# A change to a kernel

A Trainium2 kernel in Tile. Each change is traced through the code before it is run; then its result is given, and at the end why.

## The inputs

From the reference program:

~~~python
D_MODEL = 1024
BATCH = 1
SEQ = 1024
DEPTH = 1
DEC_BATCH = 1
DEC_SEQ = 1024
PAST_LEN = 128
ATT_HEADS = 8
HEAD_DIM = 64
ATT_WIDTH = ATT_HEADS * HEAD_DIM
SSM_WIDTH = D_MODEL - ATT_WIDTH
SSM_GROUP_CH = 16
SSM_GROUPS = SSM_WIDTH // SSM_GROUP_CH
SSM_STATE = 64
MIX_WIDTH = ATT_WIDTH + SSM_WIDTH
IN_COLS = 3 * ATT_WIDTH + SSM_WIDTH
D_FF = 4 * D_MODEL
PLE_DIM = 256
NUM_BUCKETS = 32
REL_MAX_DISTANCE = 1024
DIL_WINDOWS = (128, 512, 2048)
DIL_RATES = (1, 4, 16)
DT_MIN = 0.001
DT_MAX = 0.1
RMS_EPS = 1e-6
NEG_INF = -1e30
kernel_name = 'hybrid_s5_dilated_attention_encoder'
_first_inputs = setup_inputs
_narrow_inputs = setup_inputs
~~~

The reference program's inputs, by name, type and shape:

~~~text
x_prompt: float32 [1, 1024, 1024]
x_sample: float32 [1, 1024, 1024]
p_prompt: float32 [1, 1, 1024, 256]
p_sample: float32 [1, 1, 1024, 256]
rel_bias: float32 [32, 8]
g_mix: float32 [1, 1024]
w_in: float32 [1, 1024, 2048]
ssm_a_re: float32 [1, 2, 32, 64]
ssm_a_im: float32 [1, 2, 32, 64]
ssm_log_dt: float32 [1, 2, 32]
ssm_b_re: float32 [1, 2, 32, 64, 16]
ssm_b_im: float32 [1, 2, 32, 64, 16]
ssm_c_re: float32 [1, 2, 32, 16, 64]
ssm_c_im: float32 [1, 2, 32, 16, 64]
ssm_d: float32 [1, 32, 16]
w_glu: float32 [1, 512, 512]
b_glu: float32 [1, 512]
g_att_out: float32 [1, 512]
g_ssm_out: float32 [1, 512]
w_out: float32 [1, 1024, 1024]
g_mlp: float32 [1, 1024]
w_mlp1: float32 [1, 1024, 4096]
w_mlp2: float32 [1, 4096, 1024]
g_ple: float32 [1, 1024]
w_ple_gate: float32 [1, 1024, 1024]
w_ple_proj: float32 [1, 256, 1024]
g_final: float32 [1024]
~~~

## The kernel

This version passes the check below. Parts that the changes do not touch are left out, as marked.

~~~python
import math
from contextlib import ExitStack
import concourse.bass as bass
import concourse.tile as tile
from concourse import mybir
from concourse._compat import with_exitstack
from concourse.masks import make_identity
F32 = mybir.dt.float32
F32R = mybir.dt.float32r
BF16 = mybir.dt.bfloat16
I32 = mybir.dt.int32
AF = mybir.ActivationFunctionType
ALU = mybir.AluOpType
PSUM = bass.MemoryType.PSUM
P = 128
S = 1024
D = 1024
NG = 32
NCK = 128
NEG = -1e30
def exp_accurate(nc, pool, out, z, n):
    MAGIC = 12582912.0
    k = pool.tile([P, n], F32, tag="ex_k", name="ex_k")
    r = pool.tile([P, n], F32, tag="ex_r", name="ex_r")
    q = pool.tile([P, n], F32, tag="ex_q", name="ex_q")
    ki = pool.tile([P, n], I32, tag="ex_i", name="ex_i")
# ... lines 27 to 38 left out
def cmul(eng, o_re, o_im, a_re, a_im, b_re, b_im, t1, t2):
    eng.tensor_tensor(t1, a_re, b_re, op=ALU.mult)
    eng.tensor_tensor(t2, a_im, b_im, op=ALU.mult)
    eng.tensor_tensor(o_re, t1, t2, op=ALU.subtract)
    eng.tensor_tensor(t1, a_re, b_im, op=ALU.mult)
    eng.tensor_tensor(t2, a_im, b_re, op=ALU.mult)
    eng.tensor_tensor(o_im, t1, t2, op=ALU.add)
def ssm_params(nc, c, pool, ps, ident, a_re, a_im, log_dt, b_re, b_im, c_re, c_im, d, mask16):
    v = nc.vector
    W = NG
    def t(name, shape=None):
        return pool.tile([P] + (shape or [W]), F32, tag=name, name=name)
    def keep(name, shape):
        return c.tile([P] + shape, F32, tag=name, name=name)
# ... lines 53 to 56 left out
    pst = ps.tile([P, 4, P], F32, tag="gp", name="p_ps")
    for i in range(2):
        nc.tensor.transpose(pst[:, i], raw[:, i], ident)
    are = t("p_are")
    aim = t("p_aim")
# ... lines 62 to 79 left out
    MAGIC = 12582912.0
# ... lines 81 to 85 left out
    PI = 3.1415925
# ... lines 87 to 100 left out
        def b(x):
            return x[:, k:k + 1].to_broadcast([P, k, W])
# ... lines 103 to 138 left out
    def b8(x):
        return x.unsqueeze(2).to_broadcast([P, W, 8])
# ... lines 141 to 157 left out
class Ssm:
    def __init__(self, nc, tabs, pool, ps, pk, ident, b_re, b_im, c_re, c_im, d, mask16, u_scr, y_scr):
        self.nc, self.tabs, self.pool, self.ps, self.pk, self.ident = nc, tabs, pool, ps, pk, ident
        self.io = (b_re, b_im, c_re, c_im, d)
        self.mask16, self.u_scr, self.y_scr = mask16, u_scr, y_scr
        self.st = {}
    def t(self, name, shape, tag=None, bufs=1):
        return self.pool.tile([P] + shape, F32, tag=tag or name, name=name, bufs=bufs)
    def tables(self, b):
        t, g0 = self.t, 4 * b
        low, high = (x[:, :, g0:g0 + 4] for x in self.tabs[0:2])
        ec, es = t("s_ec", [4, 8, 16]), t("s_es", [4, 8, 16])
        y = t("s_y1", [2, 4, 8, 16], "s_r0")
        sh = [P, 4, 8, 16]
        h = [high[:, i].unsqueeze(3).to_broadcast(sh) for i in range(2)]
        w = [low[:, i].unsqueeze(2).to_broadcast(sh) for i in range(2)]
        cmul(self.nc.gpsimd, ec, es, h[0], h[1], w[0], w[1], y[:, 0], y[:, 1])
        self.st["e", b] = tuple(x.rearrange("p g h l -> p g (h l)") for x in (ec, es))
    def inputs(self, b):
        nc, t, v, g0 = self.nc, self.t, self.nc.vector, 4 * b
        b_re, b_im = self.io[0:2]
        _, _, _, _, pwt_re, pwt_im, _, fre, fim = self.tabs
        braw = t("s_braw", [2, 4, 16])
        for i, x in enumerate((b_re, b_im)):
            for dr in range(2):
                nc.sync.dma_start(out=braw[64 * dr:64 * dr + 64, i], in_=x[dr, g0:g0 + 4].rearrange("g n h -> n g h"))
        u = t("s_u", [4, 256], bufs=2)
        nc.sync.dma_start(out=u, in_=self.u_scr[g0:g0 + 4].rearrange("g s h q c -> (s h) g (q c)"))
        bb = t("s_bb", [2, 4, 16])
        x1, x2 = t("s_x1", [4, 16]), t("s_x2", [4, 16])
        fr = fre[:, g0:g0 + 4].unsqueeze(2).to_broadcast([P, 4, 16])
        fi = fim[:, g0:g0 + 4].unsqueeze(2).to_broadcast([P, 4, 16])
        cmul(v, bb[:, 0], bb[:, 1], fr, fi, braw[:, 0], braw[:, 1], x1, x2)
        bz = t("s_bz", [2, 2, 4, 16])
        v.memset(bz, 0.0)
        v.tensor_copy(bz[0:64, 0], bb[0:64])
        v.tensor_copy(bz[64:128, 1], bb[64:128])
        wt = t("s_wt", [2, 4, 8, 16])
        w1 = t("s_w1", [4, 8, 16], "s_w")
        sh = [P, 4, 8, 16]
        qre = pwt_re[:, g0:g0 + 4].unsqueeze(3).to_broadcast(sh)
        qim = pwt_im[:, g0:g0 + 4].unsqueeze(3).to_broadcast(sh)
        bre_ = bb[:, 0].unsqueeze(2).to_broadcast(sh)
        bim_ = bb[:, 1].unsqueeze(2).to_broadcast(sh)
        cmul(v, wt[:, 0], wt[:, 1], qre, qim, bre_, bim_, w1, wt[:, 1])
        self.st["in", b] = (u, bz, wt)
    def head(self, b):
        nc, t, v, e, g0 = self.nc, self.t, self.nc.vector, self.nc.gpsimd, 4 * b
        rho = self.tabs[6]
        u, _, wt = self.st["in", b]
        ec, es = self.st["e", b]
        w = t("s_w", [2, 4, P])
        for i in range(2):
            pw = self.ps.tile([P, 4, P], F32, tag="gp", name="s_pw")
            for g in range(4):
                nc.tensor.transpose(pw[:, g], wt[:, i, g].rearrange("p s h -> p (s h)"), self.ident)
            nc.scalar.copy(w[:, i], pw)
        r0 = t("s_r0", [8, NCK])
        nc.scalar.copy(r0.rearrange("p (g q) c -> p g (q c)", g=4),
                       rho[:, g0:g0 + 4].unsqueeze(2).to_broadcast([P, 4, 256]))
        e.memset(r0[0:64, :, 0:1], 0.0)
        e.memset(r0[64:128, :, NCK - 1:NCK], 0.0)
        bre, bim = t("s_br", [4, 256]), t("s_bi", [4, 256])
        t1, t2 = t("s_t1", [4, 256]), t("s_t2", [4, 256])
        for g in range(0, 4, 2):
            for i, dst in enumerate((bre, bim)):
                pb = self.ps.tile([P, 2, 256], F32, tag="gp", name="s_pb")
                for k in range(2):
                    nc.tensor.matmul(pb[:, k], w[:, i, g + k], u[:, g + k], start=True, stop=True)
                nc.scalar.copy(dst[:, g:g + 2], pb)
        C_, S_ = self.tb(ec), self.tb(es)
        q4 = self.q4
        v.tensor_tensor(q4(t1), q4(bre), C_, op=ALU.mult)
        v.tensor_tensor(q4(t2), q4(bim), S_, op=ALU.mult)
        v.tensor_tensor(t1, t1, t2, op=ALU.subtract)
        v.tensor_tensor(q4(t2), q4(bre), S_, op=ALU.mult)
        v.tensor_tensor(q4(bim), q4(bim), C_, op=ALU.mult)
        v.tensor_tensor(bim, bim, t2, op=ALU.add)
        def flat(x):
            return x.rearrange("p a b -> p (a b)")
        n = 8 * NCK
        for src, dst in ((t1, bre), (bim, t2)):
            sv = src.rearrange("p g (q c) -> p (g q) c", q=2)
            e.memset(sv[0:64, :, NCK - 1:NCK], 0.0)
            e.memset(sv[64:128, :, 0:1], 0.0)
            e.memset(flat(dst)[0:64, 0:1], 0.0)
            e.memset(flat(dst)[64:128, n - 1:n], 0.0)
            v.tensor_tensor_scan(flat(dst)[0:64, 1:n], flat(r0)[0:64, 1:n], flat(src)[0:64, 0:n - 1], 0.0,
                                 op0=ALU.mult, op1=ALU.add)
            v.tensor_tensor_scan(flat(dst)[64:128, 0:n - 1][:, ::-1], flat(r0)[64:128, 0:n - 1][:, ::-1],
                                 flat(src)[64:128, 1:n][:, ::-1], 0.0, op0=ALU.mult, op1=ALU.add)
        self.st["h", b] = (bre, bim, t1, t2)
    @staticmethod
    def q4(x):
        return x.rearrange("p g (q c) -> p g q c", q=2)
    @staticmethod
    def tb(x):
        return x.unsqueeze(2).to_broadcast([P, 4, 2, NCK])
    def outputs(self, b):
        nc, t, v, g0 = self.nc, self.t, self.nc.vector, 4 * b
        ps, ident = self.pk, self.ident
        _, _, c_re, c_im, d = self.io
        _, _, pv_re, pv_im, _, _, _, _, _ = self.tabs
        bz = self.st["in", b][1]
        craw = t("s_craw", [2, P], "s_a")
        v.memset(craw, 0.0)
        for i, cc in enumerate((c_re, c_im)):
            nc.sync.dma_start(out=craw[0:64, i].rearrange("p (d n) -> p d n", d=2),
                              in_=cc[:, g0:g0 + 4].rearrange("d g h n -> (g h) d n"))
        dcol = t("s_d", [4])
        nc.sync.dma_start(out=dcol[0:16], in_=d[g0:g0 + 4].rearrange("g h -> h g"))
        ct = t("s_ct", [2, 4, 16])
        pc = ps.tile([P, 4, P], F32, tag="gk", name="s_pc")
        for i in range(2):
            nc.tensor.transpose(pc[:, i], craw[:, i], ident)
        nc.scalar.copy(ct.rearrange("p a g h -> p a (g h)"), pc[:, 0:2, 0:64])
        vre, vim = t("s_vre", [4, 10, 16], bufs=2), t("s_vim", [4, 10, 16], bufs=2)
        v1 = t("s_v1", [4, 10, 16], "s_a")
        sh = [P, 4, 10, 16]
        cre = ct[:, 0].unsqueeze(2).to_broadcast(sh)
        cim = ct[:, 1].unsqueeze(2).to_broadcast(sh)
        pre = pv_re[:, g0:g0 + 4].unsqueeze(3).to_broadcast(sh)
        pim = pv_im[:, g0:g0 + 4].unsqueeze(3).to_broadcast(sh)
        v.tensor_tensor(vre, cre, pre, op=ALU.mult)
        v.tensor_tensor(v1, cim, pim, op=ALU.mult)
        v.tensor_tensor(vre, vre, v1, op=ALU.subtract)
        v.tensor_tensor(vim, cre, pim, op=ALU.mult)
        v.tensor_tensor(v1, cim, pre, op=ALU.mult)
        v.scalar_tensor_tensor(vim.rearrange("p a b c -> p (a b c)"), vim.rearrange("p a b c -> p (a b c)"), -1.0,
                               v1.rearrange("p a b c -> p (a b c)"), op0=ALU.mult, op1=ALU.subtract)
        pk = ps.tile([P, 2, P], F32, tag="gk", name="s_pk")
        for dr in range(2):
            s0 = 0 if dr == 0 else 2
            for g in range(4):
                o = pk[:, dr, 16 * g:16 * g + 16]
                nc.tensor.matmul(o, vre[:, g, s0:s0 + 8].rearrange("p s h -> p (s h)"), bz[:, dr, 0, g],
                                 start=True, stop=False)
                nc.tensor.matmul(o, vim[:, g, s0:s0 + 8].rearrange("p s h -> p (s h)"), bz[:, dr, 1, g],
                                 start=False, stop=True)
        kt = t("s_kt", [2, 176], "s_a")
        v.memset(kt, 0.0)
        nc.scalar.copy(kt[:, :, 0:64], pk[:, :, 0:64])
        kf = t("s_kf", [4, 15, 16])
        for g in range(0, 4, 2):
            pk2 = ps.tile([P, 2, 2, P], F32, tag="gk", name="s_pk2")
            for i in range(2):
                for dr in range(2):
                    nc.tensor.transpose(pk2[:, i, dr], kt[:, dr, 16 * (g + i):16 * (g + i) + P], ident)
            kff = kf[0:16, g:g + 2].rearrange("p g a b -> p g (a b)")
            nc.scalar.copy(kff[:, :, 0:128], pk2[0:16, :, 1])
            nc.scalar.copy(kff[:, :, 128:240], pk2[0:16, :, 0, 16:128])
            v.tensor_tensor(kf[0:16, g:g + 2, 7], kf[0:16, g:g + 2, 7], pk2[0:16, :, 0, 0:16], op=ALU.add)
            for i in range(2):
                v.scalar_tensor_tensor(kf[0:16, g + i, 7], self.mask16[0:16], dcol[0:16, g + i:g + i + 1],
                                       kf[0:16, g + i, 7], op0=ALU.mult, op1=ALU.add)
        self.st["out", b] = (vre, vim, kf)
    def shifts(self, b):
        vre, vim, kf = self.st["out", b]
        tt = self.t("s_t", [4, P])
        for s in range(8):
            self.nc.sync.dma_start(out=tt[16 * s:16 * s + 16],
                                   in_=kf[0:16].rearrange("p g a b -> p g (a b)")[:, :, 16 * (7 - s):16 * (7 - s) + 128])
        self.st["out", b] = (vre, vim, tt)
    def back(self, b):
        e, v = self.nc.gpsimd, self.nc.vector
        ec, es = self.st["e", b]
        sre, bim, t1, sim = self.st["h", b]
        C_, S_, q4 = self.tb(ec), self.tb(es), self.q4
        x = self.t("s_x", [4, 256], "s_r0")
        e.tensor_tensor(q4(t1), q4(sre), C_, op=ALU.mult)
        v.tensor_tensor(q4(bim), q4(sim), C_, op=ALU.mult)
        e.tensor_tensor(q4(x), q4(sim), S_, op=ALU.mult)
        v.tensor_tensor(q4(sre), q4(sre), S_, op=ALU.mult)
        e.tensor_tensor(t1, t1, x, op=ALU.add)
        v.tensor_tensor(bim, bim, sre, op=ALU.subtract)
    def tail(self, b):
        nc, t, g0 = self.nc, self.t, 4 * b
        u = self.st["in", b][0]
        vre, vim, tt = self.st["out", b]
        _, bim, t1, _ = self.st["h", b]
        y = t("s_y", [4, 256], "s_t2")
        for g in range(0, 4, 2):
            py = self.ps.tile([P, 2, 256], F32, tag="gp", name="s_py")
            for k in range(2):
                nc.tensor.matmul(py[:, k], tt[:, g + k], u[:, g + k], start=True, stop=False)
                nc.tensor.matmul(py[:, k], vre[:, g + k, 1:9].rearrange("p s h -> p (s h)"), t1[:, g + k],
                                 start=False, stop=False)
                nc.tensor.matmul(py[:, k], vim[:, g + k, 1:9].rearrange("p s h -> p (s h)"), bim[:, g + k],
                                 start=False, stop=True)
            nc.scalar.activation(y[:, g:g + 2], py, AF.Copy, scale=0.5)
        for s in range(8):
# ... lines 349 to 364 left out
def rstd_newton(nc, ss, n_feat, shape, tags, names):
    v = nc.vector
    a, r, q = (pl.tile([P] + shape, F32, tag=tag, name=names + x) for (pl, tag), x in zip(tags, "arq"))
    v.tensor_scalar(a, ss, 1.0 / n_feat, 1e-6, op0=ALU.mult, op1=ALU.add)
    v.tensor_scalar(r.bitcast(I32), a.bitcast(I32), -0.5, 1597463007.0, op0=ALU.mult, op1=ALU.add)
    for _ in range(3):
        if shape == [1]:
            v.scalar_tensor_tensor(q, r, a, r, op0=ALU.mult, op1=ALU.mult)
        else:
            v.tensor_tensor(q, r, r, op=ALU.mult)
            v.tensor_tensor(q, q, a, op=ALU.mult)
# ... lines 376 to 378 left out
class Act:
    def __init__(self, pool, nk=8, tag="act", bufs=None):
        self.hi, self.lo = {}, {}
        for th in range(2):
            for kq in range(nk // 4):
                for d, n in ((self.hi, "h"), (self.lo, "l")):
                    d[kq, th] = pool.tile([P, 4, 512], F32R, tag=tag, name=f"{tag}{n}{kq}{th}")
    def rhs(self, k, th):
        return self.hi[k // 4, th][:, k % 4], self.lo[k // 4, th][:, k % 4]
    def lhs(self, k, T):
        c = slice(P * (T % 4), P * (T % 4) + P)
        return self.hi[k // 4, T // 4][:, k % 4, c], self.lo[k // 4, T // 4][:, k % 4, c]
    def put(self, nc, kq, T, ps):
        c = slice(P * (T % 4), P * (T % 4) + P)
        hi, lo = self.hi[kq, T // 4][:, :, c], self.lo[kq, T // 4][:, :, c]
        nc.scalar.copy(hi, ps)
        return nc.vector.tensor_tensor(lo, ps, hi.bitcast(F32), op=ALU.subtract)
def mm3(nc, out, l, r, first, last):
    nc.tensor.matmul(out, l[0], r[0], start=first, stop=False)
    nc.tensor.matmul(out, l[0], r[1], start=False, stop=False)
    nc.tensor.matmul(out, l[1], r[0], start=False, stop=last)
class Weights:
    def __init__(self, nc, raw, pool, lo_eng):
        self.nc, self.raw, self.pool, self.lo_eng = nc, raw, pool, lo_eng
    def load(self, src, shape, eng=None):
        nc = self.nc
        eng = eng or self.lo_eng
        w = self.raw.tile([P] + shape, F32, tag="raw", name="wraw")
        hi = self.pool.tile([P] + shape, F32R, tag="wh", name="whi")
        lo = self.pool.tile([P] + shape, F32R, tag="wl", name="wlo")
        nc.sync.dma_start(out=w, in_=src)
        nc.scalar.copy(hi, w)
        eng.tensor_tensor(lo, w, hi.bitcast(F32), op=ALU.subtract)
        return hi, lo
    def cols(self, w, c0, nk=8, eng=None):
        return self.load(w[:, c0:c0 + P].rearrange("(k p) c -> p k c", p=P), [nk, P], eng)
    def rows(self, w, k0, c0, width=512):
        return self.load(w[P * k0:P * k0 + 2 * P, c0:c0 + width].rearrange("(k p) c -> p k c", p=P), [2, width])
def tok_rows(ap, T):
    return ap[P * T:P * T + P]
NL = 896
LOAD_AHEAD = 300
FIRST_AHEAD = 2500
GLU_AT = (1, 3)
def bias_lines(nc, pool, ps, rel_bias, onehot, maskadd, lines):
    oh = pool.tile([P, NL], F32, name="oh")
    rb = pool.tile([P, P], F32, name="rb")
    ma = pool.tile([8, NL], F32, name="ma")
    ln = pool.tile([8, NL], F32, name="ln")
    nc.sync.dma_start(out=oh, in_=onehot)
    nc.sync.dma_start(out=ma, in_=maskadd)
    nc.vector.memset(rb, 0.0)
    nc.sync.dma_start(out=rb[0:32, 0:8], in_=rel_bias)
    for i in range(2):
        c = slice(448 * i, 448 * i + 448)
        pl = ps.tile([P, 448], F32, tag="gp", name="b_ps")
        nc.tensor.matmul(pl, rb, oh[:, c], start=True, stop=True)
        nc.vector.tensor_tensor(ln[:, c], pl[0:8], ma[:, c], op=ALU.add)
    nc.sync.dma_start(out=lines, in_=ln.unsqueeze(1).to_broadcast([8, P, NL]))
def rstd_rows(nc, small, srcs, n, junks):
    m = len(srcs)
    ss = small.tile([P, m], F32, tag="ss", name="ss")
    for i, src in enumerate(srcs):
        nc.scalar.activation(junks[i], src, AF.Square, accum_out=ss[:, i:i + 1])
    return rstd_newton(nc, ss, n, [m], [(small, "na"), (small, "nr"), (small, "nq")], "n")
def norm_to_act(nc, small, ps, tag, ident, act, T0, srcs, dsts, gbc, nk=8, junks=None):
    r = rstd_rows(nc, small, srcs, nk * P, junks or dsts)
    last = None
    for t, (src, dst) in enumerate(zip(srcs, dsts)):
        nc.vector.scalar_tensor_tensor(dst, src, r[:, t:t + 1], gbc, op0=ALU.mult, op1=ALU.mult)
        for kq in range(nk // 4):
            pt = ps.tile([P, 4, P], F32, tag=tag, name="n_ps")
            for i in range(4):
                k = 4 * kq + i
                nc.tensor.transpose(pt[:, i], dst[:, P * k:P * k + P], ident)
            last = act.put(nc, kq, T0 + t, pt)
    return last
class PhaseA:
    def __init__(self, nc, tc, ctx, early, g_mix, w_in, ident, scr):
        self.nc, self.w_in, self.ident, self.scr = nc, w_in, ident, scr
        self.wraw = early
        def pool(name, bufs, **k):
            return ctx.enter_context(tc.tile_pool(name=name, bufs=bufs, reuse_waits="tile", **k))
# ... lines 462 to 464 left out
        self.sm = pool("As", 4)
        self.pg = pool("Ag", 3, space=PSUM)
        self.pp = pool("Agp", 2, space=PSUM)
        self.gbc = early.tile([P, 2, 640], F32, tag="bt", name="gmix", bufs=1).rearrange("p a b -> p (a b)")[:, 0:D]
        self.g_mix = g_mix
        self.last = None
        self.W = Weights(nc, self.wraw, self.wp, nc.vector)
    def norm(self, x, xp, groups=(4, 4), loads=()):
        nc = self.nc
        act = Act(self.actp)
        T = 0
        for gi, n in enumerate(groups):
            xts = []
            for t in range(n):
                xt = xp.tile([P, D], F32, tag="xt", name="xt")
                nc.sync.dma_start(out=xt, in_=tok_rows(x, T + t))
                xts.append(xt)
            if loads:
                loads[gi]()
            junks = [self.zp.tile([P, D], BF16, tag="zl", name="junk") for _ in range(n)]
# ... lines 485 to 487 left out
    def moved(self, act, store):
        dr = self.scr["act"]
        tiles = [d[kq, th] for th in range(2) for d in (act.hi, act.lo) for kq in range(2)]
        for i, t in enumerate(tiles):
            t = t.bitcast(F32).rearrange("p k c -> p (k c)")
            if store:
                self.nc.sync.dma_start(out=dr[i], in_=t)
            else:
                self.nc.sync.dma_start(out=t, in_=dr[i])
        return act
    def wu(self, f, eng=None):
        return self.W.cols(self.w_in, 1536 + P * f, eng=eng)
    def fm(self, act, th, wb):
        o = self.pg.tile([P, 512], F32, tag="g", name="ag")
        for k in range(8):
            mm3(self.nc, o, (wb[0][:, k], wb[1][:, k]), act.rhs(k, th), k == 0, k == 7)
        return o
    def u(self, s, act, wbs):
        nc, scr = self.nc, self.scr
        for th in range(2):
            for f in range(4):
                o = self.fm(act, th, wbs[f])
                us = self.zp.tile([P, 8, 64], F32, tag="zh", name="us")
                nc.scalar.copy(us, o.rearrange("p (c s) -> p s c", s=8))
                for g in range(8):
                    nc.sync.dma_start(out=scr["u"][8 * f + g, :, :, s, 64 * th:64 * th + 64].rearrange("s h c -> h s c"),
                                      in_=us[16 * g:16 * g + 16])
    def wqk(self, pp):
        return [(nm, i, 2 * pp + k, self.W.cols(self.w_in, 512 * i + P * (2 * pp + k)))
                for k in range(2) for i, nm in enumerate(("zq", "zk"))]
    def qk(self, s, act, between):
        nc, scr = self.nc, self.scr
        for pp in range(2):
            ws = self.wqk(pp)
            for th in range(2):
                between(2 * pp + th)
                c = slice(512 * th, 512 * th + 512)
                for nm, i, p, wb in ws:
                    o = self.fm(act, th, wb)
                    hi = self.zp.tile([P, 512], F32R, tag="zh", name="zh")
                    lo = self.zp.tile([P, 512], F32R, tag="zl", name="zl")
                    sc = 0.125 if i == 0 else 1.0
                    nc.scalar.activation(hi, o, AF.Copy, scale=sc)
                    nc.vector.scalar_tensor_tensor(lo, o, sc, hi.bitcast(F32), op0=ALU.mult, op1=ALU.subtract)
                    nc.sync.dma_start(out=scr[nm, s, p][0][:, c], in_=hi.bitcast(F32))
                    nc.sync.dma_start(out=scr[nm, s, p][1][:, c], in_=lo.bitcast(F32))
    def v(self, s, act, between=None):
        nc, scr = self.nc, self.scr
        wbs = [self.W.rows(self.w_in, 2 * i, 1024) for i in range(4)]
        for T in range(8):
            if between and T == 4:
                between()
            o = self.pg.tile([P, 512], F32, tag="g", name="ag")
# ... lines 541 to 543 left out
            hi = self.zp.tile([P, 512], F32R, tag="zh", name="vh")
            lo = self.zp.tile([P, 512], F32R, tag="zl", name="vl")
            nc.scalar.copy(hi, o)
            nc.vector.tensor_tensor(lo, o, hi.bitcast(F32), op=ALU.subtract)
            for i, t in enumerate((hi.bitcast(F32), lo.bitcast(F32))):
                dst = scr["zv", s][i]
                nc.sync.dma_start(out=dst[64 + P * T:64 + P * T + P], in_=t)
# ... lines 551 to 554 left out
class PhaseB:
    def __init__(self, nc, tc, ctx, early, ident, scr):
        self.nc, self.tc, self.ident, self.scr = nc, tc, ident, scr
        self.early = early
        def pool(name, bufs, **k):
            return ctx.enter_context(tc.tile_pool(name=name, bufs=bufs, reuse_waits="tile", **k))
        self.ld = [pool("Bl0", 1)]
        self.sp = pool("Bs", 3)
        self.ptp = pool("Bpt", 3)
        self.op = pool("Bo", 2)
        self.ap = pool("Ba", 1)
        self.sm = pool("Bsm", 2)
        self.ld.append(pool("Bl1", 1))
        self.ps_g = pool("Bpg", 2, space=PSUM)
        self.ps_s = pool("Bps", 2, space=PSUM)
        self.ps_t = pool("Bpt2", 2, space=PSUM)
        self.ps_o = pool("Bpo", 1, space=PSUM)
        self.ps_x = pool("Bpx", 1, space=PSUM)
    def pair(self, s, p, n):
        nc, scr, ident = self.nc, self.scr, self.ident
        v = nc.vector
        vc, v64, q, k = [], [], [], []
        ld = self.ld[n % 2]
        def first(shape, dt, tag, name):
            if n % 2:
                return ld.tile(shape, dt, tag=name, name=name)
            return self.early.tile(shape, dt, tag=tag, name=name, bufs=3 if tag == "raw" else 1)
        with self.tc.high_priority(offset=FIRST_AHEAD if n == 0 else LOAD_AHEAD):
            for h in range(2):
                t = first([P, S], F32R, "raw", f"q{h}") if h == 0 else ld.tile([P, S], F32R, tag=f"q{h}", name=f"q{h}")
                r = slice(64 * h, 64 * h + 64)
                for hl in range(2):
                    nc.sync.dma_start(out=t[64 * hl:64 * hl + 64].bitcast(F32), in_=scr["zq", s, p][hl, r])
                q.append(t)
                ks = []
                for hl in range(2):
                    t = first([P, S], F32R, "raw", f"k{h}{hl}") if h == 0 else ld.tile([P, S], F32R, tag=f"k{h}{hl}", name=f"k{h}{hl}")
                    for i in range(2):
                        nc.sync.dma_start(out=t[64 * i:64 * i + 64].bitcast(F32), in_=scr["zk", s, p][hl, r])
                    ks.append(t)
                k.append(ks)
            for hl in range(2):
                zv = scr["zv", s][hl][:, P * p:P * p + P]
                a = ld.tile([P, 4, 2, P], F32R, tag=f"vc{hl}", name=f"vc{hl}")
                for r in range(4):
                    nc.sync.dma_start(out=a[:, r].bitcast(F32),
                                      in_=zv[64:1088].rearrange("(f m r) e -> r m f e", m=P, r=4)[r])
                vc.append(a)
                b = ld.tile([P, 9, P], F32R, tag=f"v64{hl}", name=f"v64{hl}")
                nc.sync.dma_start(out=b.bitcast(F32), in_=zv.rearrange("(j m) e -> m j e", m=P))
                v64.append(b)
            bt = first([P, 2, 640], F32, "bt", "bt")
            lines = scr["lines"]
            for h in range(2):
                o = lines.offset + (2 * p + h) * P * NL + 127
                nc.sync.dma_start(out=bt[:, h, 0:256], in_=bass.AP(lines.tensor, o, [[NL - 1, P], [1, 256]]))
                nc.sync.dma_start(out=bt[:, h, 256:640], in_=bass.AP(lines.tensor, o + 384, [[NL - 1, P], [1, 384]]))
        sta = self.sm.tile([P, 2, 2, 8], F32, tag="sta", name="sta")
        stb = self.sm.tile([P, 4, 2, 2, 2], F32, tag="stb", name="stb")
        ota = self.op.tile([P, S], F32, tag="ota", name="ota")
        otb = self.op.tile([P, S], F32, tag="otb", name="otb")
        for blk in range(8):
            isA, b = blk < 4, blk % 4
            po = self.ps_o.tile([P, 2, 256], F32, tag="po", name="po")
            for h in range(2):
                pss = self.ps_s.tile([P, 2, 256], F32, tag="ps", name="pss")
                sb = self.sp.tile([P, 2, 256], F32, tag="sb", name="sb")
                for u in range(2):
                    w = slice(0, 256)
                    if isA:
                        i = 2 * b + u
                        w = slice(64 if i == 0 else 0, 192 if i == 7 else 256)
                        ql = q[h][:, P * i:P * i + P]
                        kr = [k[h][hl][:, P * i - 64 + w.start:P * i - 64 + w.stop] for hl in range(2)]
                        bias = bt[:, h, w]
                        nm, dn = sta[:, 0, h, i:i + 1], sta[:, 1, h, i:i + 1]
                    else:
                        ql = q[h][:, 512 * u + b:512 * u + b + 509:4]
                        kr = [k[h][hl][:, b:S:4] for hl in range(2)]
                        bias = bt[:, h, 384 - P * u:640 - P * u]
                        nm, dn = stb[:, b, 0, h, u:u + 1], stb[:, b, 1, h, u:u + 1]
                    nc.tensor.matmul(pss[:, u, w], ql, kr[0], start=True, stop=False)
                    nc.tensor.matmul(pss[:, u, w], ql, kr[1], start=False, stop=True)
                    if w.start:
                        v.memset(sb[:, u, 0:w.start], 0.0)
# ... lines 640 to 644 left out
                pt = self.ps_t.tile([P, 4, P], F32, tag="pt", name="pt")
                for u in range(2):
                    for kt in range(2):
                        slot = 2 * u + kt if isA else 2 * kt + u
                        nc.tensor.transpose(pt[:, slot], sb[:, u, P * kt:P * kt + P], ident)
                hi = self.ptp.tile([P, 4, P], F32R, tag="pth", name="pth")
                lo = self.ptp.tile([P, 4, P], F32R, tag="ptl", name="ptl")
                nc.scalar.copy(hi, pt)
                v.tensor_tensor(lo, pt, hi.bitcast(F32), op=ALU.subtract)
                out = po[:, h]
                if isA:
                    seq = [(2 * b + 1, slice(1, 3), slice(0, 256)), (2 * b, slice(0, 1), slice(0, 128)),
                           (2 * b + 2, slice(3, 4), slice(128, 256))]
                    vv = v64
                    for n_, (j, sl, oc) in enumerate(seq):
                        l = [vv[hl][:, j] for hl in range(2)]
                        r = [x[:, sl].rearrange("p a c -> p (a c)") for x in (hi, lo)]
                        mm3(nc, out[:, oc], l, r, n_ == 0, n_ == 2)
                else:
                    for kt in range(2):
                        l = [vc[hl][:, b, kt] for hl in range(2)]
                        r = [x[:, 2 * kt:2 * kt + 2].rearrange("p a c -> p (a c)") for x in (hi, lo)]
                        mm3(nc, out, l, r, kt == 0, kt == 1)
            for h in range(2):
                rows = slice(64 * h, 64 * h + 64)
                if isA:
                    nc.scalar.copy(ota[rows, 256 * b:256 * b + 256], po[rows, h])
                else:
                    nc.scalar.copy(otb[rows, b:S:4], po[rows, h])
        sd = scr["st", s, p]
        nc.sync.dma_start(out=sd, in_=stb.rearrange("p r k h f -> p (r k h f)"))
        sx = self.sm.tile([P, 4, 2, 2, 2], F32, tag="sx", name="sx")
        nc.sync.dma_start(out=sx.rearrange("p j k h f -> p j (k h f)"),
                          in_=bass.AP(sd.tensor, sd.offset, [[8, P], [1024, 4], [1, 8]]))
        def tk(x):
            return x.rearrange("p h (f j) -> p j h f", j=4)
        m = self.sm.tile([P, 2, 8], F32, tag="m", name="m")
        ea = self.sm.tile([P, 2, 8], F32, tag="ea", name="ea")
        eb = self.sm.tile([P, 2, 8], F32, tag="eb", name="eb")
        dn = self.sm.tile([P, 2, 8], F32, tag="dn", name="dn")
# ... lines 685 to 695 left out
        at = self.ap.tile([P, 8, 2, 64], F32, tag="at", name="at")
        tb = self.ap.tile([P, 4, 2, 64], F32, tag="tb", name="tb")
        for tq in range(2):
            for src, w, dst in ((ota, ea, at[:, 4 * tq:4 * tq + 4]), (otb, eb, tb)):
                px = self.ps_x.tile([P, 4, P], F32, tag="px", name="px")
                for i in range(4):
                    T = 4 * tq + i
                    nc.tensor.transpose(px[:, i], src[:, P * T:P * T + P], ident)
                ww = w[:, :, 4 * tq:4 * tq + 4].rearrange("p h t -> p t h").unsqueeze(3).to_broadcast([P, 4, 2, 64])
                v.tensor_tensor(dst, px.rearrange("p t (h e) -> p t h e", h=2), ww, op=ALU.mult)
# ... lines 706 to 708 left out
class Glu:
    def __init__(self, nc, tc, ctx, io, ones, scr, ps):
        self.nc, self.io, self.ones, self.scr, self.ps = nc, io, ones, scr, ps
        def pool(name, bufs, **k):
            return ctx.enter_context(tc.tile_pool(name=name, bufs=bufs, reuse_waits="tile", side="right", **k))
        self.one = pool("G1", 1)
        self.two = pool("G2", 2)
        self.W = Weights(nc, self.two, self.two, nc.gpsimd)
        self.cols = self.one.tile([P, 8], F32, name="cols")
        nc.sync.dma_start(out=self.cols[:, 0:4], in_=io["b_glu"].rearrange("(f p) -> p f", p=P))
        nc.sync.dma_start(out=self.cols[:, 4:8], in_=io["g_ssm_out"].rearrange("(f p) -> p f", p=P))
        nc.vector.tensor_scalar(self.cols, self.cols, 0.5, None, op0=ALU.mult)
    def run(self, s):
# ... lines 722 to 725 left out
        for f in range(4):
            yt = self.two.tile([P, 8, NCK], F32, tag="yt", name="yt")
            nc.sync.dma_start(out=yt, in_=scr["y"][8 * f:8 * f + 8, :, :, s].rearrange("g h t c -> (g h) t c"))
            g_ = self.one.tile([P, S], F32, tag=f"g{f}", name=f"g{f}")
            z = yt.rearrange("p s c -> p (s c)")
            e = self.one.tile([P, S], F32, tag="ge", name="ge")
# ... lines 732 to 735 left out
            v.scalar_tensor_tensor(g_.rearrange("p (c s) -> p s c", s=8), e.rearrange("p (s c) -> p s c", s=8), 1.0, yt,
                                   op0=ALU.add, op1=ALU.mult)
            gt.append(g_)
        for th in range(2):
            c = slice(512 * th, 512 * th + 512)
            hi = self.one.tile([P, 4, 512], F32R, tag="ghi", name="ghi")
            lo = self.one.tile([P, 4, 512], F32R, tag="glo", name="glo")
# ... lines 743 to 745 left out
            sq = self.one.tile([P, 512], F32, tag="sq", name="sq")
            for f in range(4):
                wb = self.W.cols(io["w_glu"], P * f, 4)
                o = self.ps.tile([P, 512], F32, tag="gp", name="glu")
                for k in range(4):
                    mm3(nc, o, (wb[0][:, k], wb[1][:, k]), (hi[:, k], lo[:, k]), k == 0, k == 3)
                sg = self.two.tile([P, 512], F32, tag="sg", name="sg")
                nc.scalar.activation(sg, o, AF.Tanh, bias=cols[:, f:f + 1], scale=0.5)
                v.scalar_tensor_tensor(gt[f][:, c], sg, 1.0, gt[f][:, c], op0=ALU.add, op1=ALU.mult)
                if f == 0:
                    nc.gpsimd.tensor_tensor(sq, gt[f][:, c], gt[f][:, c], op=ALU.mult)
                else:
                    nc.gpsimd.tensor_tensor(sg, gt[f][:, c], gt[f][:, c], op=ALU.mult)
                    nc.gpsimd.tensor_tensor(sq, sq, sg, op=ALU.add)
            o = self.ps.tile([P, 512], F32, tag="gp", name="ssq")
            nc.tensor.matmul(o, self.ones, sq, start=True, stop=True)
            r = rstd_newton(nc, o, 2048, [512], [(self.one, "ra"), (self.one, "rr"), (self.one, "rq")], "g")
            for f in range(4):
                v.scalar_tensor_tensor(gt[f][:, c], gt[f][:, c], cols[:, 4 + f:5 + f], r, op0=ALU.mult, op1=ALU.mult)
                nc.sync.dma_start(out=scr["ssm", s][f, :, c], in_=gt[f][:, c])
class AttNorm:
    def __init__(self, nc, pool, tag, small, ps, ptag, ident, g, io, scr, load=False):
        self.nc, self.pool, self.tag, self.small, self.ps, self.ptag = nc, pool, tag, small, ps, ptag
        self.ident, self.scr, self.g = ident, scr, g
        if load:
            nc.sync.dma_start(out=g, in_=io["g_att_out"].partition_broadcast(P))
    def put(self, nc, kq, T, ps):
        o = self.pool.tile([P, 4, P], F32, tag=self.tag, name="ato")
        nc.scalar.copy(o, ps)
        nc.sync.dma_start(out=self.scr["mixa", self.s][:, :, P * T:P * T + P].rearrange("f p c -> p f c"), in_=o)
    def run(self, s, T0, n):
        nc = self.nc
        self.s = s
        ats = []
        for t in range(n):
            at = self.pool.tile([P, 512], F32, tag=self.tag, name="att")
            nc.sync.dma_start(out=at, in_=self.scr["att", s][T0 + t])
            ats.append(at)
        junk = self.pool.tile([P, 512], F32, tag=self.tag, name="junk")
        norm_to_act(nc, self.small, self.ps, self.ptag, self.ident, self, T0, ats, ats, self.g, 4, [junk] * n)
class Blocks:
    def __init__(self, pool):
        self.b = {(i, j): pool.tile([P, 4, 512], F32, tag="act", name=f"blk{i}{j}") for i in range(2) for j in range(2)}
    def put(self, nc, kq, T, ps):
        return nc.scalar.copy(self.b[T // 4, kq][:, :, P * (T % 4):P * (T % 4) + P], ps)
class PhaseC:
    def __init__(self, nc, tc, ctx, io, ident, scr):
        self.nc, self.io, self.ident, self.scr = nc, io, ident, scr
        def pool(name, bufs, **k):
            return ctx.enter_context(tc.tile_pool(name="C" + name, bufs=bufs, reuse_waits="tile", **k))
# ... lines 796 to 803 left out
        self.sm = pool("n", 4)
        self.pm1 = pool("p1", 3, space=PSUM)
        self.pm2 = pool("p2", 5, space=PSUM)
    def gvec(self, src, n):
        g = self.gp.tile([P, D], F32, tag="gbc", name="gbc")
        self.nc.sync.dma_start(out=g[:, 0:n], in_=src.partition_broadcast(P))
        return g[:, 0:n]
    def norm(self, h, g, a):
        gb = self.gvec(g, D)
        for T in range(0, 8, 4):
            fts = [self.sp.tile([P, D], F32, tag="s", name="ft") for _ in range(4)]
            junks = [self.gp.tile([P, D], BF16, tag="junk", name="junk") for _ in range(4)]
            norm_to_act(self.nc, self.sm, self.pm1, "m1", self.ident, a, T, h[T:T + 4], fts, gb, 8, junks)
        return a
    def split(self, pool, tag, src, shape, lo_eng):
        hi = pool.tile([P] + shape, F32R, tag=tag[0], name="hi")
        lo = pool.tile([P] + shape, F32R, tag=tag[1], name="lo")
        self.nc.scalar.copy(hi, src)
        lo_eng.tensor_tensor(lo, src, hi.bitcast(F32), op=ALU.subtract)
        return hi, lo
    def product(self, a, b):
        nc = self.nc
        banks = [self.pm2.tile([P, 512], F32, tag="m2", name="m2") for _ in range(4)]
        a, b = ([x[:, k] for x in y for k in range(x.shape[1])] for y in (a, b))
        nk = len(a)
        for k in range(nk):
            ah, al = self.split(self.ops, ("ah", "al"), a[k], [512], nc.vector)
            bh, bl = self.split(self.ops, ("bh", "bl"), b[k], [512], nc.gpsimd)
            for t in range(4):
                c = slice(P * t, P * t + P)
                mm3(nc, banks[t], (ah[:, c], al[:, c]), (bh, bl), k == 0, k == nk - 1)
        return banks
# ... lines 836 to 838 left out
        def each(out, x, y):
            for o, p, q in zip(out, x, y):
                g.tensor_tensor(o, p, q, op=ALU.subtract)
# ... lines 842 to 856 left out
    def rows(self, w, r0, pool, tag):
        t = pool.tile([P, 2, D], F32, tag=tag, name="wr_" + tag)
        self.nc.sync.dma_start(out=t, in_=w[r0:r0 + 2 * P].rearrange("(k p) c -> p k c", p=P))
        return [t[:, :, 512 * l:512 * l + 512] for l in range(2)]
    def square_weights(self, w):
        u = {(j, m): self.rows(w, 512 * j + 256 * m, *((self.actp, "act") if j == 0 else (self.bp, "ba"[m] + "1")))
             for j in range(2) for m in range(2)}
        B = {(j, l): [u[j, m][l] for m in range(2)] for j in range(2) for l in range(2)}
        return B, [self.bp.tile([P, 2, 512], F32, tag="t2", name="t2", bufs=2) for _ in range(2)]
    def extra(self, tag):
        return self.bp.tile([P, 4, 512], F32, tag=tag, name="x_" + tag)
    def into_h(self, h, u2, new, last):
        nc = self.nc
        v = nc.vector
        def add(T, l, x, eng):
            o = h[T][:, 512 * l:512 * l + 512]
            eng.tensor_tensor(o, o, x, op=ALU.add)
        dst = {1: [(0, 0)], 2: [(0, 0)], 6: [], 5: [(0, 1), (4, 1)], 3: [(0, 1)], 7: [(4, 1), (4, 0)], 4: [(4, 0)]}
        def read(i, banks):
            for t in range(4):
                if i == 1 and new:
                    nc.scalar.copy(u2[:, t], banks[t])
                elif i in (1, 6):
                    v.tensor_tensor(u2[:, t], u2[:, t], banks[t], op=ALU.add)
                for T0, l in dst[i]:
                    add(T0 + t, l, banks[t], v)
            if i in (3, 7, 4) and last:
                T0, l = dst[i][0]
                for t in range(4):
                    add(T0 + t, l, u2[:, t], v if i == 4 else nc.gpsimd)
        return read
    def run(self, s, x, p, y):
        nc, io, scr, ident = self.nc, self.io, self.scr, self.ident
# ... lines 890 to 898 left out
        for T in range(8):
            ht = self.hp.tile([P, D], F32, tag=f"h{T}", name=f"h{T}")
            nc.sync.dma_start(out=ht, in_=tok_rows(x, T))
            h.append(ht)
        u2 = self.hp.tile([P, 4, 512], F32, tag="u2", name="u2")
        self.strassen(mix.b, self.extra("a0"), B, t2, self.into_h(h, u2, True, True))
        fa = self.norm(h, io["g_mlp"], Act(self.actp))
        u2 = self.hp.tile([P, 4, 512], F32, tag="u2", name="u2")
        for ch in range(8):
            hid = [self.bp.tile([P, 2, 2, 512], F32, tag=f"a{i}", name=f"hid{i}") for i in range(2)]
            def weights(blk):
                ws = []
                for kq in range(2):
                    w = self.raw.tile([P, 4, P], F32, tag="raw", name="w1")
                    nc.sync.dma_start(out=w, in_=io["w_mlp1"][512 * kq:512 * kq + 512, 512 * ch + P * blk:512 * ch + P * blk + P]
                                      .rearrange("(k p) c -> p k c", p=P))
                    ws.append(self.split(self.wp, ("w", "w"), w, [4, P], nc.gpsimd))
                return ws
            def hidden(blk, th, ws):
                o = pm1.tile([P, 512], F32, tag="m1", name="m1")
                for k in range(8):
                    hi, lo = ws[k // 4]
                    mm3(nc, o, (hi[:, k % 4], lo[:, k % 4]), fa.rhs(k, th), k == 0, k == 7)
                z = hid[th][:, blk // 2, blk % 2]
                nc.scalar.activation(z, o, AF.Relu)
                nc.scalar.activation(z, z, AF.Square)
# ... lines 925 to 939 left out
            if ch < 7:
                t2 = [self.bp.tile([P, 2, 512], F32, tag="t2", name="t2", bufs=2)]
                s1 = self.sp.tile([P, 2, 512], F32, tag="s", name="s1")
# ... lines 943 to 951 left out
            if s == 0:
                if ch == 0:
                    N = AttNorm(nc, self.raw, "raw", self.sm, pm1, "m1", ident, self.gvec(io["g_att_out"], 512), io, scr)
                N.run(1, ch, 1)
        pa = {}
        for th in range(2):
            for k in range(2):
                pa[th, k] = [self.wp.tile([P, 512], F32R, tag="w", name="pa") for _ in range(2)]
            for tp in range(2):
                pp = pm1.tile([P, 2, 2, P], F32, tag="m1", name="pp")
                for t in range(2):
                    pr = self.raw.tile([P, 256], F32, tag="raw", name="pr")
# ... lines 964 to 971 left out
        wph = self.actp.tile([P, 2, D], F32R, tag="act", name="wph")
        wpl = self.actp.tile([P, 2, D], F32R, tag="act", name="wpl")
        for k in range(2):
            for l in range(2):
                c = slice(512 * l, 512 * l + 512)
                wr = self.raw.tile([P, 512], F32, tag="raw", name="wr")
# ... lines 978 to 984 left out
        g22 = self.actp.tile([P, 4, 512], F32, tag="act", name="g22")
        half = []
        def gated(i, T, l, pre):
            o2 = pm1.tile([P, 512], F32, tag="m1", name="pj")
# ... lines 989 to 993 left out
            sg = self.raw.tile([P, 512], F32, tag="raw", name="sg")
# ... lines 995 to 999 left out
            if len(half) == 4:
                junks = [self.gp.tile([P, D], BF16, tag="junk", name="junk") for _ in half]
# ... lines 1002 to 1006 left out
        def read(i, banks):
            for t in range(4):
# ... lines 1009 to 1016 left out
                if i in (2, 3, 7, 4):
                    pre = self.raw.tile([P, 512], F32, tag="raw", name="pre")
# ... lines 1019 to 1022 left out
def encoder_kernel(ctx, tc, io, y_prompt, y_sample):
    nc = tc.nc
    c = ctx.enter_context(tc.tile_pool(name="const", bufs=1))
    ident = c.tile([P, P], F32, name="ident")
    make_identity(nc, ident)
    ones = c.tile([P, P], F32, name="ones")
    nc.gpsimd.memset(ones, 1.0)
    m16 = c.tile([16, 16], F32, name="m16")
# ... lines 1031 to 1040 left out
            scr["st", s, p] = tc.dram_tile([P, 32], F32, name=f"st{s}{p}")
# ... lines 1042 to 1045 left out
    with ExitStack() as ab:
        right = ExitStack()
        keep = right.enter_context(tc.tile_pool(name="keep", bufs=1, side="right"))
        early = ab.enter_context(tc.tile_pool(name="early", bufs=3, reuse_waits="tile"))
        with ExitStack() as as_:
            A = PhaseA(nc, tc, as_, early, io["g_mix"], io["w_in"], ident, scr)
            ps_gp = A.pp
            with tc.tile_pool(name="prep", bufs=1, side="right", reuse_waits="tile") as prep:
                with (tc.tile_pool(name="x", bufs=8, side="right", reuse_waits="tile") as xp,
                      tc.tile_pool(name="Ap", bufs=3, space=PSUM, reuse_waits="tile") as A.pt):
                    wbs = []
                    eng = nc.gpsimd
                    def first():
                        nc.sync.dma_start(out=A.gbc, in_=io["g_mix"].partition_broadcast(P))
                        wbs.append(A.wu(0, eng))
# ... lines 1061 to 1074 left out
            ssmp = right.enter_context(tc.tile_pool(name="ssm", bufs=1, side="right", reuse_waits="tile"))
            pk = as_.enter_context(tc.tile_pool(name="Ak", bufs=3, space=PSUM, reuse_waits="tile"))
            M = Ssm(nc, tabs, ssmp, ps_gp, pk, ident, *ssm_in, m16, scr["u"], scr["y"])
# ... lines 1078 to 1084 left out
        with ExitStack() as bs:
            B = PhaseB(nc, tc, bs, early, ident, scr)
            with ExitStack() as gs:
                G = Glu(nc, tc, gs, io, ones, scr, B.ps_g)
# ... lines 1089 to 1092 left out
            for n in range(5, 8):
                if n == 5:
                    np_ = bs.enter_context(tc.tile_pool(name="Bn", bufs=5, reuse_waits="tile", side="right"))
                    gatt = np_.tile([P, 512], F32, tag="gatt", name="gatt", bufs=1)
                    N = AttNorm(nc, np_, "an", B.sm, B.ps_g, "gp", ident, gatt, io, scr, True)
# ... lines 1098 to 1100 left out
    with ExitStack() as cs:
        C = PhaseC(nc, tc, cs, io, ident, scr)
        for s in range(2):
            C.run(s, xs[s], ps_[s], ys[s])
_INS = ["x_prompt", "x_sample", "p_prompt", "p_sample", "rel_bias", "g_mix", "w_in", "ssm_a_re", "ssm_a_im",
        "ssm_log_dt", "ssm_b_re", "ssm_b_im", "ssm_c_re", "ssm_c_im", "ssm_d", "w_glu", "b_glu", "g_att_out",
        "g_ssm_out", "w_out", "g_mlp", "w_mlp1", "w_mlp2", "g_ple", "w_ple_gate", "w_ple_proj", "g_final"]
_STEPS = (1, 2, 3, 4, 5, 6, 7, 8, 15, 27, 50, 91, 166, 305, 559)
def _constants():
    import numpy as np
    def bucket(rel):
        return sum(abs(rel) >= t for t in _STEPS) + (16 if rel > 0 else 0)
# ... lines 1113 to 1126 left out
def kernel(**inputs):
# ... lines 1128 to 1135 left out
    for name, a in given.items():
        arrays[f"in_{name}_dram"] = a
        ap = nc.dram_tensor(f"in_{name}_dram", a.shape, mybir.dt.from_np(a.dtype), kind="ExternalInput").ap()
# ... lines 1139 to 1143 left out
    outs = [nc.dram_tensor(f"out_{i}_dram", (1, S, D), F32, kind="ExternalOutput").ap() for i in range(2)]
# ... lines 1145 to 1149 left out
~~~

## The check

Each version is built for the chip and then run in the instruction-level simulator with its race detector on. The run must end, and the outputs must be finite and agree with the reference within bounds. A version can fail by a data race, a semaphore race, a deadlock, NaN or inf, wrong values, a read of memory that it has not written, or a refusal by the build. The simulator fills memory that was never written with NaN and refuses most reads of bytes that still belong to an earlier tile. Tile gives a tile its slot at its first write; tiles of one tag take their slots in the order in which the code first writes them, while other ready work may be reordered; a deadlock over slots is found when the kernel is built. The race detector takes semaphore waits and drains, with what follows from them, as order. Queue order serves between TensorE's matmuls and transposes, except in the row-tile case below; on another engine it does not order a compute instruction's write after an earlier compute instruction's read, whatever the distance. It also counts as data races, when nothing orders them, two engines on one PSUM bank and 32-partition quadrant, reads included; two matmuls from different row tiles of one tiling mode into one bank and quadrant; and two Pool instructions in which different Q7 cores both read or both write the same 16 partitions, the cores being counted from each operand's start partition. A wait on an engine's compute instruction covers its earlier compute instructions. Most reads of SBUF or PSUM bytes last written under another tensor's name are refused, padding included.

## Change 1, to the kernel above

~~~diff
--- before.py
+++ after.py
@@ -188,10 +188,6 @@
         fr = fre[:, g0:g0 + 4].unsqueeze(2).to_broadcast([P, 4, 16])
         fi = fim[:, g0:g0 + 4].unsqueeze(2).to_broadcast([P, 4, 16])
         cmul(v, bb[:, 0], bb[:, 1], fr, fi, braw[:, 0], braw[:, 1], x1, x2)
-        bz = t("s_bz", [2, 2, 4, 16])
-        v.memset(bz, 0.0)
-        v.tensor_copy(bz[0:64, 0], bb[0:64])
-        v.tensor_copy(bz[64:128, 1], bb[64:128])
         wt = t("s_wt", [2, 4, 8, 16])
         w1 = t("s_w1", [4, 8, 16], "s_w")
         sh = [P, 4, 8, 16]
@@ -200,7 +196,7 @@
         bre_ = bb[:, 0].unsqueeze(2).to_broadcast(sh)
         bim_ = bb[:, 1].unsqueeze(2).to_broadcast(sh)
         cmul(v, wt[:, 0], wt[:, 1], qre, qim, bre_, bim_, w1, wt[:, 1])
-        self.st["in", b] = (u, bz, wt)
+        self.st["in", b] = (u, bb, wt)
     def head(self, b):
         nc, t, v, e, g0 = self.nc, self.t, self.nc.vector, self.nc.gpsimd, 4 * b
         rho = self.tabs[6]
@@ -258,7 +254,7 @@
         ps, ident = self.pk, self.ident
         _, _, c_re, c_im, d = self.io
         _, _, pv_re, pv_im, _, _, _, _, _ = self.tabs
-        bz = self.st["in", b][1]
+        bb = self.st["in", b][1]
         craw = t("s_craw", [2, P], "s_a")
         v.memset(craw, 0.0)
         for i, cc in enumerate((c_re, c_im)):
@@ -285,24 +281,16 @@
         v.tensor_tensor(v1, cim, pre, op=ALU.mult)
         v.scalar_tensor_tensor(vim.rearrange("p a b c -> p (a b c)"), vim.rearrange("p a b c -> p (a b c)"), -1.0,
                                v1.rearrange("p a b c -> p (a b c)"), op0=ALU.mult, op1=ALU.subtract)
-        pk = ps.tile([P, 2, P], F32, tag="gk", name="s_pk")
-        for dr in range(2):
-            s0 = 0 if dr == 0 else 2
-            for g in range(4):
-                o = pk[:, dr, 16 * g:16 * g + 16]
-                nc.tensor.matmul(o, vre[:, g, s0:s0 + 8].rearrange("p s h -> p (s h)"), bz[:, dr, 0, g],
-                                 start=True, stop=False)
-                nc.tensor.matmul(o, vim[:, g, s0:s0 + 8].rearrange("p s h -> p (s h)"), bz[:, dr, 1, g],
-                                 start=False, stop=True)
-        kt = t("s_kt", [2, 176], "s_a")
-        v.memset(kt, 0.0)
-        nc.scalar.copy(kt[:, :, 0:64], pk[:, :, 0:64])
         kf = t("s_kf", [4, 15, 16])
         for g in range(0, 4, 2):
-            pk2 = ps.tile([P, 2, 2, P], F32, tag="gk", name="s_pk2")
+            pk2 = ps.tile([P, 2, 2, P], F32, tag="gk", name="s_pk")
             for i in range(2):
                 for dr in range(2):
-                    nc.tensor.transpose(pk2[:, i, dr], kt[:, dr, 16 * (g + i):16 * (g + i) + P], ident)
+                    n = slice(64 * dr, 64 * dr + 64)
+                    for x, vx in enumerate((vre, vim)):
+                        nc.tensor.matmul(pk2[0:16, i, dr], bb[n, x, g + i],
+                                         vx[n, g + i, 2 * dr:2 * dr + 8].rearrange("p s h -> p (s h)"),
+                                         start=x == 0, stop=x == 1)
             kff = kf[0:16, g:g + 2].rearrange("p g a b -> p g (a b)")
             nc.scalar.copy(kff[:, :, 0:128], pk2[0:16, :, 1])
             nc.scalar.copy(kff[:, :, 128:240], pk2[0:16, :, 0, 16:128])
@@ -419,7 +407,7 @@
 NL = 896
 LOAD_AHEAD = 300
 FIRST_AHEAD = 2500
-GLU_AT = (1, 3)
+GLU_AT = (0, 2)
 def bias_lines(nc, pool, ps, rel_bias, onehot, maskadd, lines):
     oh = pool.tile([P, NL], F32, name="oh")
     rb = pool.tile([P, P], F32, name="rb")
@@ -565,10 +553,10 @@
         self.ap = pool("Ba", 1)
         self.sm = pool("Bsm", 2)
         self.ld.append(pool("Bl1", 1))
+        self.ps_s = pool("Bps", 2, space=PSUM)
+        self.ps_o = pool("Bpo", 1, space=PSUM)
         self.ps_g = pool("Bpg", 2, space=PSUM)
-        self.ps_s = pool("Bps", 2, space=PSUM)
         self.ps_t = pool("Bpt2", 2, space=PSUM)
-        self.ps_o = pool("Bpo", 1, space=PSUM)
         self.ps_x = pool("Bpx", 1, space=PSUM)
     def pair(self, s, p, n):
         nc, scr, ident = self.nc, self.scr, self.ident
~~~

### Trace

1. The hunks, in order.
- `inputs`: removes tile `s_bz`, its VectorE memset and two copies out of `bb`.
- `inputs`: `self.st["in", b]` now carries `bb` (tag `s_bb`, bufs=1, shape [P, 2, 4, 16]) in place of `bz`.
- `outputs`: reads `bb` from that state.
- `outputs`: removes PSUM tile `pk` (tag `gk`) with 16 matmuls, `kt` (tag `s_a`) with its memset and copy, and the transposes. Adds 8 matmuls per `pk2` tile (tag `gk`, renamed `s_pk`) into `pk2[0:16, i, dr]`, with operands on partitions `n`.
- `GLU_AT` goes from (1, 3) to (0, 2).
- `PhaseB`: PSUM pools are opened in the order Bps, Bpo, Bpg, Bpt2, Bpx, with the same bufs.

2. Who writes `bb` before the new read? `cmul(v, bb[:, 0], bb[:, 1], fr, fi, braw[:, 0], braw[:, 1], x1, x2)` writes both planes on all 128 partitions, 4 groups by 16 channels. The new read `bb[n, x, g + i]` takes x in 0..1 and g + i in 0..3, and both lie inside what was written. `vre` and `vim` are written whole by the `tensor_tensor` chain above the loop. The slice `2 * dr:2 * dr + 8` is 0:8 or 2:10 of a dimension of 10. No unwritten byte is read.

3. Does the longer life of `bb` block a slot? Before the change `s_bb` was released after `inputs(b)`, and `s_bz`, also bufs=1, lived until `outputs(b)`. Now `s_bb` lives until the matmuls of `outputs(b)`. The first write of `bz` for b+1 sat in `inputs(b+1)`, and the first write of `bb` for b+1 sits in the same function, one `cmul` earlier. That write needs the release by `outputs(b)`. The matmuls there depend on `bb(b)`, `vre`, `vim`, `ct`, `craw` and a `gk` slot, and none of these is produced by `inputs(b+1)`. The printed lines show no cycle. The order of calls to `inputs` and `outputs` is in an omitted part of `Ssm`.

4. Values. The old path computed pk[(s h), dr, 16g + h'] as a sum over 128 partitions of v[p, (s h)] · bz[p, dr, x, g, h'], with `bz` zero outside half dr. That reduces to a sum over partitions 64dr..64dr+63. After the copy into `kt` and the transpose of columns 16(g+i)..16(g+i)+127, rows 0:16 of `pk2[:, i, dr]` held [h', (s h)]. The new matmul computes lhsT.T @ rhs with lhsT = `bb[n, x, g + i]` of shape [64, 16] and rhs of shape [64, 128]. The output is [16, 128] = [h', (s h)], summed over the same 64 partitions and over x. `2 * dr` equals the old `s0` of 0 or 2. The arithmetic is unchanged.

5. Readers of `pk2`. They are `pk2[0:16, :, 1]`, `pk2[0:16, :, 0, 16:128]` and `pk2[0:16, :, 0, 0:16]`, all on partitions 0:16. The four (i, dr) blocks cover those partitions in every column, so each byte read has a writer under the name `s_pk`.

6. Accumulation bits. `pk2` is 2·2·128·4 = 2048 bytes per partition, exactly one bank. For g = 0 the issue order is:
- (i0, dr0): x0 start, x1 stop, columns 0:128.
- (i0, dr1): columns 128:256.
- (i1, dr0): columns 256:384.
- (i1, dr1): columns 384:512.

Each `start` clears the bits of the bank on quadrant 0, but in program order the previous group has already issued its last matmul, and clearing leaves the data alone. In program order no open group loses its bits.

7. Operand legality. lhsT and rhs both start at partition 0 for dr = 0 and at partition 64 for dr = 1, and both are SBUF fp32. The output starts at PSUM partition 0 with 128 columns, within one bank. The Trainium skill, "TensorE: Matmul & The Clock Gate", states that the row position of a tile follows where the operands start in SBUF and the column position follows where the output starts in PSUM, at 0, 32, 64 or 96. Starts of 0 and 64 with output start 0 meet that rule.

8. Which tiles of the array do these matmuls use? By the rule in step 7, dr = 0 has K = 64 at row position 0 and dr = 1 has K = 64 at row position 64. Both have M = 16 at column position 0. The shapes are the same, so the tiling mode is the same, and the row tiles differ. The removed matmuls and transposes all read 128 partitions, so the old code never had two row tiles here.

9. Do the two row tiles meet in one bank and quadrant? Matmul 2 (i0, dr0, x1, rows 0:64) writes `pk2[0:16, 0, 0]`, bytes 0..511. Matmul 3 (i0, dr1, x0, rows 64:128) writes `pk2[0:16, 0, 1]`, bytes 512..1023. They share the bank and share quadrant 0, partitions 0:16. The Trainium skill, "PSUM — Partial Sum Buffer", states that different row tiles may not access the same bank at the same time, that software must synchronise them, and that two such writes into one bank and quadrant were measured to collide. Disjoint columns do not separate them.

10. Does anything order matmul 2 before matmul 3? They are neighbours on the TensorE queue. Tile gives two TensorE instructions queue order only, and the check does not accept queue order across row tiles. A wait on matmul 3 would count only if it followed from the completion of matmul 2. Matmul 3 needs `bb`, `vre` and the slot of `pk2`, all produced on other engines before matmul 1 could run, and none of them downstream of matmul 2. The first reader, `nc.scalar.copy(kff[:, :, 0:128], pk2[0:16, :, 1])`, comes after the writes and puts no wait between them. The same unordered pair recurs at matmuls 4/5 and 6/7, so three switches of row tile per tile. It recurs again for g = 2 and for every b up to the last block. The conflict is structural and appears on every schedule, at the first call of `outputs`.

11. Removed blocks and their waits. The tag `s_a` loses `kt` and keeps `craw` then `v1`, which shortens its chain. The tag `gk` loses one tile per call, leaving `pc` and two `pk2` in 3 slots. The removed VectorE memsets and copies ordered only `bz` and `kt`, and neither is read any more. SBUF use falls.

12. `GLU_AT`. Its use lies in the omitted lines 1089 to 1092 of `encoder_kernel`. `Glu.run` reads `scr["y"]` and takes `gp` slots from `B.ps_g`, but its place among the pairs cannot be traced from the printed lines. It belongs to phase B.

13. PSUM pool order. The banks are 2 + 1 + 2 + 2 + 1 = 8, as before, and each tile is 2048 bytes. The reorder changes which phase A banks each pool inherits, and every pool is opened with `reuse_waits="tile"`, which supplies the wait on the previous owner.

14. Weighing. Values, coverage, shapes and space close in steps 2 to 7, 11 and 13. Step 10 leaves two matmuls from row tiles 0 and 64 writing one bank and quadrant with only queue order between them. It is certain on every schedule and sits in `outputs`, which uses the `Ak` pool of the phase A scope, so it comes ahead of anything from `GLU_AT` or the pool order. A refusal at build would come earlier, but no printed operand breaks a stated rule. The forecast is a data race, reported as a PSUM bank conflict on `s_pk`.

Verdict before the run: it fails with a data race (chance of passing: 5 in 100).

### Result

The version failed with a data race.

~~~text
PsumBankConflict: PSUM bank conflict (core 0): PE WRITE(s_pk_1478) and the earlier PE WRITE(s_pk_1478) both use PSUM bank 7, partitions 0-31, and nothing orders them: the earlier instruction is PE instruction #553 and engine PE is only synchronized with PE instructions through #540. PSUM collision: two Tensor Engine matmuls from different row tiles (stationary operands at SBUF partitions 0 and 64, tiling mode 64x32) write the same PSUM bank quadrant (partitions 0-15 and 0-15) without ordering. The PE array runs different row tiles of one tiling mode concurrently; on trn2 this is NRT error 1004 (PSUM_COLLISION) at 4 or more fp32 columns per matmul and silently wrong sums at 1-2 columns.
Prior Instruction I-1480 :  PE Matmult wait:S[DVE_49]>=333 out=[dt.float32@s_pk_1478_set:[[512, 16], [1, 128]]] in=[dt.float32@s_vim_1469_set:[[640, 64], [1, 128]], dt.float32@s_bb_1440_set+64:[[128, 64], [1, 16]]] start_tensor_calc=False stop_tensor_calc=True tile_size=(64, 32) tile_position=(0, 0) 
Current Instruction I-1481 :  PE Matmult out=[dt.float32@s_pk_1478_set+128:[[512, 16], [1, 128]]] in=[dt.float32@s_vre_1468_set+40992:[[640, 64], [1, 128]], dt.float32@s_bb_1440_set+8192:[[128, 64], [1, 16]]] start_tensor_calc=True stop_tensor_calc=False tile_size=(64, 32) tile_position=(64, 0) 
~~~

## Trying a fix

Steps 9 and 10 found this: I-1480 reads from partition 0, I-1481 from 64, and both write bank 7 of s_pk_1478, with PE synchronized only through #540. Each dr needs its own bank. No other printed matmul takes half its partitions.

~~~diff
--- before.py
+++ after.py
@@ -284,16 +284,16 @@
         kf = t("s_kf", [4, 15, 16])
         for g in range(0, 4, 2):
-            pk2 = ps.tile([P, 2, 2, P], F32, tag="gk", name="s_pk")
+            pk2 = [ps.tile([P, 2, P], F32, tag="gk", name=f"s_pk{dr}") for dr in range(2)]
             for i in range(2):
                 for dr in range(2):
                     n = slice(64 * dr, 64 * dr + 64)
                     for x, vx in enumerate((vre, vim)):
-                        nc.tensor.matmul(pk2[0:16, i, dr], bb[n, x, g + i],
+                        nc.tensor.matmul(pk2[dr][0:16, i], bb[n, x, g + i],
                                          vx[n, g + i, 2 * dr:2 * dr + 8].rearrange("p s h -> p (s h)"),
                                          start=x == 0, stop=x == 1)
             kff = kf[0:16, g:g + 2].rearrange("p g a b -> p g (a b)")
-            nc.scalar.copy(kff[:, :, 0:128], pk2[0:16, :, 1])
-            nc.scalar.copy(kff[:, :, 128:240], pk2[0:16, :, 0, 16:128])
-            v.tensor_tensor(kf[0:16, g:g + 2, 7], kf[0:16, g:g + 2, 7], pk2[0:16, :, 0, 0:16], op=ALU.add)
+            nc.scalar.copy(kff[:, :, 0:128], pk2[1][0:16])
+            nc.scalar.copy(kff[:, :, 128:240], pk2[0][0:16, :, 16:128])
+            v.tensor_tensor(kf[0:16, g:g + 2, 7], kf[0:16, g:g + 2, 7], pk2[0][0:16, :, 0:16], op=ALU.add)
             for i in range(2):
                 v.scalar_tensor_tensor(kf[0:16, g + i, 7], self.mask16[0:16], dcol[0:16, g + i:g + i + 1],
~~~

Each PSUM tile now receives one row tile only, and two live tiles never share a bank. A call takes five gk tiles instead of three, at most two needed together after pc, and three slots suffice. A slot's next writer waits for the ScalarE or VectorE reader, which waited for the matmuls. PSUM stays at eight banks. What remains is a fault in phase B that the early stop hid, from GLU_AT or the pool order. Chance of passing: 87 in 100.

The patched version passed the check.

The run confirms that one `s_pk` tile per `dr` removes the reported conflict, and no later fault showed; the patched version was not run on a chip. The patch cures the fault and keeps the change. It gives up the one-bank tile: five `gk` tiles per call share three slots, so within a call the `g = 2` pair can take the slot of `pc` for one tile, and its other tile waits for the readers of a tile of the first pair. `GLU_AT` and the pool order were not tested alone.

## Why change 1 failed

The deciding rule is in the message and in the Trainium skill, "PSUM — Partial Sum Buffer": different row tiles of one tiling mode run concurrently and may not write one bank and quadrant unordered, even in disjoint columns. Before the change, the matmuls contracted over all 128 partitions through the zero-padded `bz`, so they had one row tile. With 128 fp32 columns per matmul, the skill page gives error 1004 on a chip.

The trace in hindsight. The forecast was right, and steps 9 and 10 decided it. Step 3 (call order of `inputs` and `outputs`) and step 12 (`GLU_AT`) rested on left-out lines, and the ordering in step 14 partly did. The patched version keeps the longer life of `bb`, `GLU_AT = (0, 2)` and the new pool order, so those doubts are settled for the simulator only. The trace named no second fault, and the passing run showed none.

To carry over. When a change gives matmuls of one tiling mode operands that start at different row positions, as slices at partitions 0 and 64 do, check whether they write the same PSUM bank and quadrant. If they do, queue order does not separate them: a completion wait or an explicit drain must order the writes, or they must go to different banks or quadrants, or to one row tile. In Tile, one PSUM tile for each row tile does this, since two live tiles never share a bank.
